# A change to a kernel

A Trainium2 kernel in raw Bass. Each change is traced through the code before it is run; then its result is given, and at the end why.

## The inputs

From the reference program:

~~~python
D_MODEL = 1024
BATCH = 1
SEQ = 256
DEPTH = 2
GRID_W = 64
NA_HEADS = 8
NA_HEAD_DIM = 64
NA_WIDTH = NA_HEADS * NA_HEAD_DIM
NA_WIN_ROWS = 8
NA_WIN_COLS = 16
NA_COL_BLOCK = NA_WIN_COLS
NA_KEY_COL_BLOCK = 2 * NA_WIN_COLS
DIFF_HEADS = 4
DIFF_HEAD_DIM = 64
DIFF_QK_WIDTH = DIFF_HEADS * 2 * DIFF_HEAD_DIM
DIFF_V_WIDTH = DIFF_HEADS * 2 * DIFF_HEAD_DIM
MLA_HEADS = 8
MLA_NOPE_DIM = 64
MLA_ROPE_DIM = 32
MLA_V_DIM = 64
MLA_Q_RANK = 384
MLA_KV_RANK = 256
MLA_WIDTH = MLA_HEADS * MLA_V_DIM
N_BRANCH = 3
BRANCH_WIDTH = 512
D_IN = 3 * NA_WIDTH + 2 * DIFF_QK_WIDTH + DIFF_V_WIDTH + MLA_Q_RANK + MLA_KV_RANK + MLA_ROPE_DIM + N_BRANCH * D_MODEL
D_FF = -(-8 * D_MODEL // (3 * 256)) * 256
ROPE_THETA = 500000.0
DIFF_ROT_DIM = DIFF_HEAD_DIM // 4
Q_BLOCK = 128
DN_ALPHA = (2 * DEPTH) ** 0.25
DN_BETA = (8 * DEPTH) ** -0.25
LN_EPS = 1e-5
RMS_EPS = 1e-6
CHUNK = 128
N_HEADS = 8
N_KV_HEADS = 2
HEAD_DIM = 64
GQA_GROUP = N_HEADS // N_KV_HEADS
SG_HEADS = 8
CONV_W = 3
def setup_inputs(seed=0):
    out = dict(first_inputs(seed))
    for name, value in second_inputs(seed + 1).items():
        if name != "x":
            out[name + "_2"] = value
    return out
def setup_inputs(seed=0):
    import zlib
    import numpy as np
    out = dict(_drawn_inputs(seed))
    spreads = {}
    factors = {'b_gate': 8.0,
     'na_rpb': 8.0,
     'diff_subln_g': 8.0,
     'mla_q_norm_g': 8.0,
     'mla_kv_norm_g': 8.0,
     'w_mla_qb': 3.157,
     'k_norm_g_2': 2.686,
     'sg_norm_g_2': 3.865,
     'conv_b_2': 3.826}
    for name, (base, spread) in spreads.items():
        noise = np.random.default_rng([zlib.crc32(name.encode()), seed]).standard_normal(out[name].shape)
        drawn = base * np.exp(spread * noise) if base else spread * noise
        out[name] = __import__('jax').numpy.asarray(drawn.astype(out[name].dtype))
    for name, factor in factors.items():
        out[name] = (out[name] * factor).astype(out[name].dtype)
    return out
~~~

## The kernel

This version passes the check below. Parts that the changes do not touch are left out, as marked.

~~~python
from contextlib import ExitStack
from collections import defaultdict, namedtuple
from itertools import chain
import math
import concourse.bass as bass
from concourse import mybir
F32 = mybir.dt.float32
F32R = mybir.dt.float32r
BF16 = mybir.dt.bfloat16
ALU = mybir.AluOpType
ACT = mybir.ActivationFunctionType
AX = mybir.AxisListType
P = 128
S = 256
D = 1024
DEPTH = 2
RING = 3
SPLIT = 4
PIECE = 2048
FF = 2816
FC = 256
NSTEP = FF // FC
NA_W, DIFF_W = 1536, 1536
MLA_Q, MLA_KV, MLA_R = 384, 256, 32
# ... lines 25 to 30 left out
C = NA_W
WINDOWS = (0, 8, 24, 32)
SBUF = (
# ... lines 34 to 43 left out
SEMS = (
# ... lines 45 to 50 left out
    "dve_step", "act_step", "pool_step",
    "moments", "rstd",
    "normed",
    "x_sq", "x_root", "qk_sq", "qk_root", "vv_sq", "vv_root", "out_sq", "out_root",
# ... lines 55 to 68 stand in the diff
        super().__init__(int)
    def up(self, name, n=1):
        self[name] += n
        return self[name]
def ffn_names(b, L, lag):
    seq = [((b, L, "up", c), (PIECE, PIECE)) for c in range(lag)]
    for c in range(lag, NSTEP):
        seq += [((b, L, "up", c), (PIECE, PIECE)), ((b, L, "dn", c - lag), (PIECE,))]
    return seq + [((b, L, "dn", c), (PIECE,)) for c in range(NSTEP - lag, NSTEP)]
def hidden_blocks(m, c):
    if c % 3 < 2:
        return [x[:, c % 3 * 2:c % 3 * 2 + 2, :] for x in (m.aTh, m.aTl)]
    return [x[:, 0:2, :] for x in (m.bTh, m.bTl)]
# ... lines 82 to 89 stand in the diff
        seq += [((1, L, "q", j), (3 * 384,)) for j in range(2)]
        seq += [((1, L, "kv", j), (2 * 512,)) for j in range(2)]
        seq += [((1, L, "b", 0, j), (PIECE,)) for j in range(2)]
        seq += [((1, L, "g", 1, j), (PIECE, PIECE)) for j in range(2)]
        seq += [((1, L, "b", 1, j), (PIECE,)) for j in range(2)]
        seq += [((1, L, "g", 2, j), (PIECE, PIECE)) for j in range(2)]
# ... lines 96 to 98 left out
    for L in range(DEPTH):
# ... lines 100 to 103 left out
def by_columns(ap):
    return ap.rearrange("p (r w c) -> p w r c", r=4, w=4)
def columns(ap):
    return ap.rearrange("p (w r c) -> p w r c", r=4, w=4)
def spread(ap, shape, axis=1):
    return ap.unsqueeze(axis).broadcast_to(shape)
def build(nc, t, out):
    first, after, call, size = {}, {}, {}, []
    for name, pieces in gemm_names():
        first[name], after[name], call[name] = len(size), len(size) + len(pieces), len(call) + 1
        size += pieces
    with ExitStack() as ctx:
        sb = [ctx.enter_context(nc.sbuf_tensor(name, shape, dt)) for name, shape, dt in SBUF]
        ps = ctx.enter_context(nc.psum_tensor("ps", [P, 8, 512], F32))
# ... lines 118 to 123 stand in the diff
        k = Kernel(nc, t, out, m, s, (s.raw0, s.raw1, s.raw2), (s.free0, s.free1, s.free2), size, first, after, call,
                   {}, [], {})
        tensor_program(k)
        sync_program(k)
# ... lines 128 to 130 left out
def sync_program(k):
    SP, t, m, s = k.nc.sync, k.t, k.m, k.s
    n = Count()
    def load_piece(src, kts, width, src2=None):
        i = n["piece"]
        slot = i % RING
        dst = m.raw[:, slot, 0:kts * width].rearrange("p (k w) -> p k w", k=kts)
        if src2 is not None:
            parts = [(dst[:, :, 0:width // 2], src), (dst[:, :, width // 2:width], src2)]
        elif kts > 1:
            h = (kts + 1) // 2
            parts = [(dst[:, 0:h], src[:, 0:h]), (dst[:, h:kts], src[:, h:kts])]
        else:
            h = width // 2
            parts = [(dst[:, :, 0:h], src[:, :, 0:h]), (dst[:, :, h:width], src[:, :, h:width])]
        if i >= RING:
            SP.wait_ge(s.w_lo, i - RING + 1)
        for d, a in parts:
            SP.dma_start(d, a).then_inc(k.raws[slot], 16)
        n.up("piece")
# ... lines 151 to 172 left out
    def out_of_psum(name):
        for th in range(2):
            bank, nth = k.bank[name, th]
            SP.wait_ge(k.free[bank], nth)
# ... lines 177 to 179 left out
    for L in range(DEPTH):
        w1 = t["w_in"][L].rearrange("(k p) n -> p k n", p=P)
        def load_cols(c0, width):
            for kt in (0, 4):
                load_piece(w1[:, kt:kt + 4, c0:c0 + width], 4, width)
        def load_gates(i):
            for j in range(2):
                load_cols(PROJ + i * D + j * 512, 512)
# ... lines 188 to 198 stand in the diff
        for w, k0 in enumerate(WINDOWS):
            for r in range(4):
                p0 = r % 2 * 64 + k0
                SP.dma_start(m.rpb[32 * r:32 * r + 32, 2 * w:2 * w + 2, :, P:S],
                             m.proj[p0:p0 + 32, r // 2, 1024:1536].rearrange("p (a b e) -> p a b e", a=2, b=2)).then_inc(s.windows_in, 16)
        load_cols(MLA_COL + MLA_Q, MLA_KV + MLA_R)
# ... lines 205 to 213 left out
        SP.dma_start(m.vec[:, 0:D], t["b_gate"][L:L + 1, 2 * D:3 * D].broadcast_to([P, D])).then_inc(s.gate_b2, 16)
# ... lines 215 to 223 left out
        SP.dma_start(m.vec[:, 0:D], t["ln1_g"][L:L + 1, :].broadcast_to([P, D])).then_inc(s.ln_in, 16)
        SP.dma_start(m.vec[:, D:2 * D], t["ln1_b"][L:L + 1, :].broadcast_to([P, D])).then_inc(s.ln_in, 16)
# ... lines 226 to 230 left out
        SP.dma_start(m.vec[:, 0:D], t["ln_g"][L + 1:L + 2, :].broadcast_to([P, D])).then_inc(s.vec, 16)
        SP.dma_start(m.vec[:, D:2 * D], t["ln_b"][L + 1:L + 2, :].broadcast_to([P, D])).then_inc(s.vec, 16)
    for L in range(DEPTH):
        w2 = t["w_in_2"][L].rearrange("(k p) n -> p k n", p=P)
        for c0 in (0, 512, VV2, U2):
# ... lines 236 to 247 left out
    for th in range(2):
# ... lines 249 to 251 left out
def pool_program(k):
    PO, t, m, s = k.nc.gpsimd, k.t, k.m, k.s
    n = Count()
    def rsqrt(sem, dst, hv, mul, eps, out=None):
        PO.wait_ge(sem, n.up(sem.name))
        PO.tensor_scalar(dst, dst, mul, eps, ALU.mult, ALU.add).then_inc(s.pool_step, 1)
        PO.wait_ge(s.pool_step, n.up("step"))
        PO.tensor_tensor(dst, dst, hv, ALU.pow).then_inc(out or s.rstd, 1)
    def rsqrt_moment(th):
        PO.wait_ge(s.moments, n.up("moments"))
        dst = m.small[:, th:th + 1]
        PO.tensor_scalar(dst, m.mv[:, th, 1:2], 1.0, LN_EPS, ALU.mult, ALU.add).then_inc(s.pool_step, 1)
        PO.wait_ge(s.pool_step, n.up("step"))
        PO.tensor_tensor(dst, dst, m.half[:, 0:1], ALU.pow).then_inc(s.rstd, 1)
    def rows(o, w):
        return m.small[:, o:o + w], m.half[:, 0:w]
    PO.wait_ge(s.init, 1)
    for th in range(2):
# ... lines 270 to 272 left out
    def rope_tables(L):
# ... lines 274 to 276 left out
        else:
            PO.dma_start(m.cw, t["conv"][0]).then_inc(s.conv_w, 16)
        for i in range(2):
            gain = m.brow[:, i * 64:i * 64 + 64].rearrange("p (a z d) -> p a z d", a=2, z=2)
            for j in range(2):
                for th in range(2):
                    angle = m.rope[:, th, 48 + 32 * j:80 + 32 * j].rearrange("p (a d) -> p a d", a=2)
                    c0 = D + 768 + i * 128 + j * 64
# ... lines 285 to 288 left out
    for L in range(DEPTH):
        PO.dma_start(m.pcol[:, 0:6], t["pcol1"][L]).then_inc(s.lay, 16)
        PO.dma_start(m.lamc[:], t["lamc"][L:L + 1, :].broadcast_to([P, 2])).then_inc(s.lay, 16)
        PO.dma_start(m.gate[:, 0, 0:256], t["lam"][L:L + 1, :].broadcast_to([P, 256])).then_inc(s.lay, 16)
        PO.wait_ge(s.lay, 64 * (L + 1))
        PO.wait_ge(s.normed, 8 * L + 4)
        PO.dma_start(m.vec[:], t["b_gate"][L:L + 1, 0:2 * D].broadcast_to([P, 2 * D])).then_inc(s.gate_b, 16)
# ... lines 296 to 298 left out
        if L + 1 < DEPTH:
            PO.wait_ge(s.negm, 24 * L + 8)
# ... lines 301 to 308 left out
    for L in range(DEPTH):
# ... lines 310 to 318 left out
        for th in range(2):
            rsqrt(s.x_sq, *rows(28 + th, 1), 1.0 / D, RMS_EPS, out=s.x_root)
        if L + 1 < DEPTH:
            PO.wait_ge(s.conv_sum, 2 * NSTEP * (L + 1))
            PO.dma_start(m.cw, t["conv"][L + 1]).then_inc(s.conv_w, 16)
def tensor_program(k):
    PE, m, s = k.nc.tensor, k.m, k.s
    ps = m.ps
    n = Count()
    def gemm(name, kts, outs, width, stat, first=True, last=True, toff=0, ths=(0, 1), parts=None, before=None):
# ... lines 329 to 334 left out
        for th in ths:
            kt = 0
            for i, c in enumerate(kts):
# ... lines 338 to 343 left out
                for j in range(c):
# ... lines 345 to 352 left out
                    for b, o in enumerate(outs(th)):
                        mm = PE.matmul(o, al, hi[:, j, b], start=False, stop=last and j == c - 1 and i == len(kts) - 1)
                    kt += 1
                    if th == 0 and i == len(kts) - 1 and j == c - 1:
                        mm.then_inc(s.th0_sum, 1)
# ... lines 358 to 364 stand in the diff
                slot, j, end = (i0 + kt // 4) % SPLIT, kt % 4, kt == 7
                before(pair, kt)
# ... lines 367 to 373 stand in the diff
                        PE.matmul(ps[:, b, 0:S], lo, m.xTh[:, kt], start=False, stop=False)
                        mm = PE.matmul(ps[:, b, 0:S], hi, m.xTl[:, kt], start=False, stop=end)
                        continue
                    if not end:
                        PE.matmul(ps[:, b, :], hi, m.xT[:, kt], start=kt == 0, stop=False)
                    mm = PE.matmul(ps[:, b, 0:S], lo, m.xTh[:, kt], start=False, stop=False)
                    if end:
                        mm = PE.matmul(ps[:, b, :], hi, m.xT[:, kt], start=False, stop=True)
                if pair == 0 and end:
                    mm.then_inc(s.th0_sum, 1)
                if pair == 1 and j == 3:
                    mm.then_inc(s.w_used, 1)
                    n.up("pieces")
# ... lines 387 to 390 left out
    xT, aT, bT = (m.xTh, m.xTl), (m.aTh, m.aTl), (m.bTh, m.bTl)
# ... lines 392 to 397 left out
        for kt in range(4):
# ... lines 399 to 401 left out
    def turn_x(th, n4, ready=None):
        if ready:
            bank, nth = k.bank[ready, th]
            PE.wait_ge(k.free[bank], nth)
# ... lines 406 to 408 left out
    def x_ready(th, kt):
        if kt in (0, 4):
# ... lines 411 to 419 left out
    def half(name, th, kts, width, stat, toff=0, before=None):
        i0, b = k.first[name], next_bank(name, th)
        o, kt = ps[:, b, 0:width], 0
        for i, count in enumerate(kts):
            hi, lo = [x[:, (i0 + i) % SPLIT, 0:count * width].rearrange("p (k w) -> p k w", k=count)
                      for x in (m.whi, m.wlo)]
            if th == 0:
                PE.wait_ge(s.w_lo, i0 + i + 1)
            for j in range(count):
                if before:
                    before(th, kt)
                ah, al = [x[:, toff + kt, th * P:(th + 1) * P] for x in stat]
                end = j == count - 1 and i == len(kts) - 1
                PE.matmul(o, ah, hi[:, j, :], start=kt == 0, stop=False)
                PE.matmul(o, ah, lo[:, j, :], start=False, stop=False)
                mm = PE.matmul(o, al, hi[:, j, :], start=False, stop=end)
                kt += 1
                if th == 0 and end:
                    mm.then_inc(s.th0_sum, 1)
                if th == 1 and j == count - 1:
                    mm.then_inc(s.w_used, 1)
                    n.up("pieces")
                if end:
                    k.halves.append((name, th))
                yield width
    def chunk(name, kts, width, stat, toff=0, before=None):
        return chain(*[half(name, th, kts, width, stat, toff, before) for th in range(2)])
    def mark(point):
        k.seen[point] = (n["pieces"], len(k.halves))
    def out_of_psum(name):
        for th in range(2):
            bank, nth = k.bank[name, th]
            PE.wait_ge(k.free[bank], nth)
    def filler(stage, steps, share):
        def fill(*point, rest=False):
            taken = 0
            while rest or taken < share:
                width = next(steps, None)
                if width is None:
                    break
                taken += width
            mark(stage + point)
        return fill
    def turn_pair(g0, g, q, kk):
        if g0 + g:
            PE.wait_ge(s.qk_out, g0 + g)
        for j, c in enumerate((q, kk)):
            for th in range(2):
                mm = PE.transpose(ps[:, 6, j * S + th * P:j * S + (th + 1) * P], m.proj[:, th, c:c + P], m.ident[:])
        mm.then_inc(s.qk_turned, 1)
    def score_pair(g0, h0, g):
        PE.wait_ge(s.qk_out, g0 + g + 1)
        if h0 + g:
            PE.wait_ge(s.exped, h0 + 2 * g)
        for th in range(2):
            for j in range(2):
                qk = m.qk[64 * j:64 * j + 64, g % 2, :]
                mm = PE.matmul(ps[:, 3 + j, th * S:(th + 1) * S], qk[:, th * P:(th + 1) * P], qk[:, S:2 * S], start=True,
# ... lines 478 to 494 stand in the diff
        PE.wait_ge(s.probs_in, p0 + i + 1)
        if p0 + i:
            PE.wait_ge(s.probs_out, p0 + i)
        for half in range(2):
            mm = PE.transpose(ps[:, 5, half * P:(half + 1) * P], m.prob[:, buf, half, 0:P], m.ident[:])
# ... lines 500 to 516 left out
        for kt in range(2):
# ... lines 518 to 524 left out
        for kt in range(2):
# ... lines 526 to 530 left out
    used, banks = [0, 0, 0], []
# ... lines 532 to 538 left out
    def bank_free(b):
        PE.wait_ge(k.free[b], used[b])
    def next_bank(name, th):
        b = banks.pop(0) if banks else n.up("halves") % 3
        if used[b]:
            PE.wait_ge(k.free[b], used[b])
# ... lines 545 to 549 left out
        for _ in range(count):
            PE.transpose(ps[:, 0, 0:P], m.ident[:], m.ident[:])
    identity_products(9)
    for L in range(DEPTH):
        def cols(*name):
            return chunk((1, L, *name), (4, 4), 512, xT)
        def branch(i, j, stat, before=None):
            return chunk((1, L, "b", i, j), (4,), 512, stat, before=before)
        if not L:
            for n4, count in ((0, 4), (1, 18)):
                turn_x(0, n4)
                identity_products(count)
        def x_ready_turn(th, kt):
            x_ready(th, kt)
# ... lines 564 to 589 stand in the diff
            fill(g, 2)
            if g:
                turn_windows(p0, 2 * g - 1, (2 * g - 1) % 4)
            fill(g, 3)
# ... lines 594 to 597 left out
        fill(5, 0, rest=True)
        g0, h0 = n.up("groups", 4) - 4, n.up("heads", 8) - 8
# ... lines 600 to 602 left out
        for i, width in enumerate(cols("g", 0, 0)):
            if i in (4, 9, 15):
                mark((1, L, "df", "pre", i))
            if i == 4:
                PE.wait_ge(s.latent_out, 2 * L + 2)
                PE.wait_ge(s.exped, h0)
# ... lines 609 to 616 left out
        def pairs_ready(m0):
            def ready(th, kt):
# ... lines 619 to 621 left out
        steps = [cols("g", 0, 1)]
# ... lines 623 to 625 left out
        fill = filler((1, L, "df"), chain(*steps), 1500)
        fill(0, 0)
        for g in range(5):
# ... lines 629 to 641 left out
            if g:
                PE.wait_ge(s.probs_out, p0 + g)
                PE.wait_ge(s.pair_out, m_na + 4)
                if y0 + g - 1:
                    PE.wait_ge(s.heads_out, y0 + g - 1)
# ... lines 647 to 652 left out
        fill(5, 0, rest=True)
        g0, h0 = n.up("groups", 8) - 8, n.up("heads", 8) - 8
        p0, m0 = n.up("probs", 8) - 8, n.up("pairs", 4) - 4
        def turn_latent(h):
            PE.wait_ge(s.qk_out, g0 + h)
# ... lines 658 to 660 left out
            mm.then_inc(s.qk_turned, 1)
        PE.wait_ge(s.rotated, 2 * L + 2)
        turn_latent(0)
        for i, width in enumerate(cols("g", 1, 0)):
# ... lines 665 to 668 left out
            if i == 11:
                PE.wait_ge(s.subln, L + 1)
                PE.wait_ge(s.exped, h0)
# ... lines 672 to 677 left out
        steps = [cols("g", 1, 1)] + [branch(1, j, bT, diff_ready) for j in range(2)] + [cols("g", 2, j) for j in range(2)]
        fill = filler((1, L, "ml"), chain(*steps), 1500)
# ... lines 680 to 703 left out
        fill(5, 0, rest=True)
        ready = pairs_ready(m0)
# ... lines 706 to 709 left out
        for width in branch(2, 0, aT, half_done):
# ... lines 711 to 721 left out
        for width in branch(2, 1, aT, half_way):
# ... lines 723 to 738 left out
        for i, (j, th, before) in enumerate(((0, 0, merged_ready), (1, 0, None), (0, 1, merged_ready), (1, 1, w_turn))):
# ... lines 740 to 750 left out
        def up(c, ths=(0, 1), parts=None, before=None):
            gemm((1, L, "up", c), (4, 4), wide((0, 1), 2 * FC), 2 * FC, xT, ths=ths, parts=parts, before=before)
        def down(c, ths=(0, 1), before=None):
            gemm((1, L, "dn", c), (2,), narrow, 512, hidden_blocks(m, c), first=c == 0, last=c == NSTEP - 1, ths=ths,
                 before=before)
# ... lines 756 to 767 left out
        up(0, before=up_turn)
# ... lines 769 to 773 left out
        for c in range(2, NSTEP):
            def ready(pair, kt):
                if c == 2 and not pair:
                    if kt == 0:
                        bank_free(2)
                    if kt == 5:
# ... lines 780 to 786 stand in the diff
                    PE.wait_ge(s.h_lo, n["h_lo"] + 1)
                down(c - 2)
        for c in range(NSTEP - 3, NSTEP):
            h_ready()
            down(c, (0,))
        down(NSTEP - 3, (1,))
        down(NSTEP - 2, (1,))
        down(NSTEP - 1, (1,), last_x_turn)
    for L in range(DEPTH):
        def x_ready_turn(th, kt):
# ... lines 797 to 799 left out
        for i, (name, kts, width, th, before) in enumerate((("q", (4, 4), 512, 0, x_ready), ("k", (8,), 256, 0, x_ready_turn),
                                                            ("q", (4, 4), 512, 1, x_ready), ("k", (8,), 256, 1, None))):
# ... lines 802 to 805 left out
        g0, h0 = n.up("groups", 4) - 4, n.up("heads", 8) - 8
        p0, m0 = n.up("probs", 8) - 8, n.up("pairs", 4) - 4
        def turn_queries(g):
            PE.wait_ge(s.qk_out, g0 + g)
# ... lines 810 to 812 left out
        for i, _ in enumerate(chunk((2, L, "vv"), (4, 4), 512, xT)):
# ... lines 814 to 817 left out
        for th in range(2):
            mm = PE.transpose(ps[:, 6, S + th * P:S + (th + 1) * P], m.proj[:, th, 512:640], m.ident[:])
        mm.then_inc(s.qk_turned, 1)
# ... lines 821 to 829 left out
        def sg_turn(gh):
            b = next_bank((2, L, "t", gh), 0)
            bank, nth = k.bank[(2, L, "m", gh), 0]
            PE.wait_ge(k.free[bank], nth)
# ... lines 834 to 840 left out
        def sg_ready(th, kt):
            if th == 0 and kt in (0, 2):
                bank, nth = k.bank[(2, L, "t", kt // 2), 0]
                PE.wait_ge(k.free[bank], nth)
        fill = filler((2, L, "at"), chain(chunk((2, L, "u"), (4, 4), 512, xT), sg_mix(0), sg_mix(1), sg_turn(0), sg_turn(1),
# ... lines 846 to 852 left out
        def turn_weights(i):
            PE.wait_ge(s.exped, h0 + i + 1)
# ... lines 855 to 862 left out
        for g in range(5):
# ... lines 864 to 868 left out
            if g < 4:
                PE.wait_ge(s.qk_out, g0 + g + 1)
                PE.wait_ge(s.exped, h0 + 2 * g)
                for th in range(2):
                    for j in range(2):
                        rows = slice(64 * j, 64 * j + 64)
                        mm = PE.matmul(ps[:, 3 + j, th * S:(th + 1) * S], m.qk[rows, g % 2, th * P:(th + 1) * P],
                                       m.qk[rows, 0, S:2 * S], start=True, stop=True)
                        if th:
                            mm.then_inc(s.scored, 1)
            if g < 3:
                turn_queries(g + 1).then_inc(s.qk_turned, 1)
            if g == 3:
                PE.wait_ge(s.pair_out, m0 + 2)
                PE.wait_ge(s.qk_out, g0 + 4)
# ... lines 884 to 901 left out
        fill(5, 1, rest=True)
# ... lines 903 to 909 left out
        for i, (j, th, before) in enumerate(((0, 0, outputs_ready), (1, 0, None), (0, 1, out_turn), (1, 1, None))):
# ... lines 911 to 928 left out
        def up(c, before=None):
            gemm((2, L, "up", c), (4, 4), wide((0, 1), 2 * FC), 2 * FC, xT, before=before)
        def up_features(c):
            def ready(pair, kt):
                if kt == 0 and c == 1 and pair:
                    PE.wait_ge(s.conv_up, 2 * NSTEP * L + 2)
                elif kt == 0 and c == 1:
                    bank_free(2)
                elif kt == 0:
# ... lines 938 to 944 stand in the diff
            gemm((2, L, "dn", c), (2,), narrow, 512, aT, first=c == 0, last=c == NSTEP - 1, toff=c % 2 * 2, ths=(th,),
                 before=before)
        def up_turn(th, kt):
# ... lines 948 to 957 left out
        up(0, before=up_turn)
# ... lines 959 to 966 left out
def scalar_program(k):
    AC, t, m, s = k.nc.scalar, k.t, k.m, k.s
    ps = m.ps
    n = Count()
    def split_to(pieces):
        while n["split"] < min(pieces, len(k.size)):
            i = n.up("split") - 1
            slot, w = i % RING, k.size[i]
            AC.wait_ge(k.raws[slot], 32 * (i // RING + 1))
            if i >= SPLIT:
                AC.wait_ge(s.w_used, i - SPLIT + 1)
            AC.activation(m.whi[:, i % SPLIT, 0:w], m.raw[:, slot, 0:w], ACT.Copy).then_inc(s.w_hi, 1)
    def split(times=1):
        split_to(n["split"] + times)
    def turn_hi_quarter(th, n4, scale=1.0):
        AC.wait_ge(s.turned, n.up("turned"))
        AC.activation(m.xTh[:, 4 * n4:4 * n4 + 4, th * P:(th + 1) * P],
                      ps[:, 4 + 2 * th + n4, :].rearrange("p (k s) -> p k s", k=4), ACT.Copy,
                      scale=scale).then_inc(s.turn_hi, 1)
# ... lines 986 to 988 left out
    def turn_hi_gains(th, n4, col):
        AC.wait_ge(s.turned, n.up("turned"))
        for kt in range(4):
            a = AC.activation(m.xTh[:, 4 * n4 + kt, th * P:(th + 1) * P], ps[:, 4 + 2 * th + n4, kt * P:(kt + 1) * P], ACT.Copy,
                              scale=m.pcol[:, col + 4 * n4 + kt:col + 4 * n4 + kt + 1])
        a.then_inc(s.turn_hi, 1)
    def wait_sum(name, th):
        if th:
            AC.wait_ge(s.w_used, k.after[name])
        else:
            AC.wait_ge(s.th0_sum, k.call[name])
    def evict(name, th):
        L, kind = name[1:3]
        bank, nth = k.bank[name, th]
        o, free = ps[:, bank, :], k.free[bank]
        root = m.small[:, th:th + 1]
        if kind in ("q", "k") and name[0] == 2:
# ... lines 1006 to 1013 left out
            AC.activation(dst, src, ACT.Square, scale=root).then_inc(free, 1)
            return
        if kind == "vv":
            v = m.proj[:, th, VV2:VV2 + 512]
            wait_sum(name, th)
            AC.activation(v, o, ACT.Gelu_apprx_tanh, scale=root).then_inc(free, 1)
            AC.wait_ge(free, nth)
            AC.activation(m.gate[:, th, 640:1152], v, ACT.Square).then_inc(s.vv_squared, 1)
        if kind == "u" and th:
            for half in range(2):
                bank, nth = k.bank[name, half]
                wait_sum(name, half)
                AC.activation(m.proj[:, half, U2:U2 + 512], ps[:, bank, :], ACT.Gelu_apprx_tanh,
                              scale=m.small[:, half:half + 1]).then_inc(k.free[bank], 1)
        if kind == "t":
            AC.wait_ge(s.turned, n.up("turned"))
            for i in range(2):
                kt = 2 * name[3] + i
                AC.activation(m.bTh[:, kt, :], o[:, i * S:(i + 1) * S], ACT.Copy,
                              scale=m.pcol[:, 4 + kt:5 + kt]).then_inc(s.turn_hi, 1)
# ... lines 1034 to 1041 stand in the diff
            q = AC.activation(m.gate[:, th, 512:512 + rank], o[:, 0:rank], ACT.Square, accum_out=m.small[:, col + th:col + th + 1])
            if th:
                q.then_inc(s.moments, 1)
            AC.activation(m.proj[:, th, c0:c0 + width], o[:, 0:width], ACT.Copy).then_inc(free, 1)
        if kind == "g":
            g = m.gate[:, th, (name[3] > 0) * D + name[4] * 512:(name[3] > 0) * D + name[4] * 512 + 512]
            AC.wait_ge(free, nth)
            AC.activation(g, g, ACT.Tanh, scale=0.5).then_inc(s.gate_tanh, 1)
        if kind == "q":
            wait_sum(name, th)
            AC.activation(m.proj[:, th, name[3] * 384:name[3] * 384 + 384], o[:, 0:384], ACT.Copy).then_inc(free, 1)
        if kind == "kv":
            c0 = 768 + name[3] * 384
            wait_sum(name, th)
            AC.activation(m.proj[:, th, c0:c0 + 384].rearrange("p (h e) -> p h e", e=96)[:, :, 0:64],
                          o.rearrange("p (h e) -> p h e", e=P)[:, :, 0:64], ACT.Copy).then_inc(s.k_out, 1)
    def catch(*point, ahead=SPLIT):
        pieces, halves = k.seen[point]
        ended = k.halves[n["halves"]:halves]
        n["halves"] = halves
        for name, th in ended:
            if name[2] != "g":
                evict(name, th)
        split_to(pieces + ahead)
        for name, th in ended:
            if name[2] == "g":
                evict(name, th)
    def exp_pair(h0, p_free, g, scale, biased=False):
        for h in (2 * g, 2 * g + 1):
            AC.wait_ge(s.negm, h0 + h + 1)
# ... lines 1072 to 1078 left out
            e.then_inc(s.exped, 1)
    def probs_out(p0, i, m_free, width=2 * S):
# ... lines 1081 to 1083 left out
        AC.activation(m.probT[:, i % 2, 0:width], ps[:, 5, 0:width], ACT.Copy).then_inc(s.probs_out, 1)
    def pair_hi(m0, g):
        AC.wait_ge(s.pairs_mixed, m0 + g + 1)
        AC.activation(m.aTh[:, g, :], ps[:, 7, (g % 2) * S:(g % 2 + 1) * S], ACT.Copy).then_inc(s.pair_hi, 1)
    def windows_hi(m0, g):
        AC.wait_ge(s.pairs_mixed, m0 + g + 1)
        AC.activation(by_columns(m.aTh[:, g, :]), columns(ps[:, 7, (g % 2) * S:(g % 2 + 1) * S]), ACT.Copy).then_inc(s.pair_hi, 1)
    def outputs_hi(kts, bank):
        AC.wait_ge(s.o_turned, n.up("o_turned"))
        for i, kt in enumerate(kts):
            a = AC.activation(m.aTh[:, kt, :], ps[:, bank, i * S:(i + 1) * S], ACT.Copy, scale=m.pcol[:, kt:kt + 1])
        a.then_inc(s.o_hi, 1)
    def blocks_hi(dst, nkt, bank0, koff=0, gain=None):
        for b in range((nkt + 1) // 2):
# ... lines 1098 to 1100 left out
            if gain is None:
                AC.activation(dst[:, koff + 2 * b:koff + 2 * b + len(kts), :], bank[:, 0:len(kts), :],
                              ACT.Copy).then_inc(s.turn_hi, 1)
            else:
                for kt in kts:
                    AC.activation(dst[:, koff + kt, :], bank[:, kt % 2, :], ACT.Copy, scale=gain(kt)).then_inc(s.turn_hi, 1)
    def out_squares(col, c0):
        for th in range(2):
# ... lines 1109 to 1111 left out
    def x_squares(th, col):
        AC.activation(m.gate[:, th, 0:D], m.x[:, th, :], ACT.Square, accum_out=m.small[:, col + th:col + th + 1]).then_inc(s.x_sq, 1)
    AC.dma_start(m.vec[:, 0:D], t["ln_g"][0:1, :].broadcast_to([P, D])).then_inc(s.vec, 16)
    AC.dma_start(m.vec[:, D:2 * D], t["ln_b"][0:1, :].broadcast_to([P, D])).then_inc(s.vec, 16)
    AC.wait_ge(s.init, 1)
    AC.activation(m.small[:, 60:61], m.half[:, 0:1], ACT.Exp)
    for L in range(DEPTH):
        if not L:
            split_to(1)
            turn_hi(0)
# ... lines 1122 to 1130 stand in the diff
            if g < 4:
                exp_pair(h0, p0 + 2 * g - 2, g, 1.0, biased=True)
            catch(1, L, "na", g, 1, ahead=0 if g else SPLIT)
            if g == 0:
# ... lines 1135 to 1150 left out
        h0, p0 = n.up("heads", 8) - 8, n.up("probs", 4) - 4
        catch(1, L, "df", 0, 0)
        for g in range(5):
# ... lines 1154 to 1161 left out
            if g:
# ... lines 1163 to 1170 left out
                y.then_inc(s.heads_out, 1)
# ... lines 1172 to 1176 left out
        h0, p0, m0 = n.up("heads", 8) - 8, n.up("probs", 8) - 8, n.up("pairs", 4) - 4
# ... lines 1178 to 1209 left out
        def up_in(c):
            AC.wait_ge(s.w_used, k.after[1, L, "up", c])
# ... lines 1212 to 1269 left out
    for L in range(DEPTH):
# ... lines 1271 to 1283 left out
        for i, ahead in ((4, SPLIT), (9, 0), (15, 0)):
            catch(2, L, "pre", i, ahead=ahead)
        h0, p0, m0 = n.up("heads", 8) - 8, n.up("probs", 8) - 8, n.up("pairs", 4) - 4
# ... lines 1287 to 1335 left out
        for th in range(2):
# ... lines 1337 to 1368 left out
        up = (2, L, "up", 0)
        for th in range(2):
# ... lines 1371 to 1374 left out
        for pair in range(2):
# ... lines 1376 to 1404 left out
def vector_program(k):
    DV, m, s = k.nc.vector, k.m, k.s
    ps = m.ps
# ... lines 1408 to 1411 left out
    def split_to(pieces):
        while n["split"] < min(pieces, len(k.size)):
            i = n.up("split") - 1
            slot, w = i % RING, k.size[i]
            DV.wait_ge(s.w_hi, i + 1)
            DV.tensor_tensor(m.wlo[:, i % SPLIT, 0:w], m.raw[:, slot, 0:w], m.whi[:, i % SPLIT, 0:w].bitcast(F32),
                             ALU.subtract).then_inc(s.w_lo, 1)
# ... lines 1419 to 1425 left out
    def apply(th, n4s=(0, 1)):
# ... lines 1427 to 1435 left out
    def turn_lo_quarter(th, n4, scale=1.0):
        h = m.xTh[:, 4 * n4:4 * n4 + 4, th * P:(th + 1) * P]
        DV.wait_ge(s.turn_hi, n.up("turn_hi"))
        DV.scalar_tensor_tensor(out=m.xTl[:, 4 * n4:4 * n4 + 4, th * P:(th + 1) * P],
                                in0=ps[:, 4 + 2 * th + n4, :].rearrange("p (k s) -> p k s", k=4), scalar=scale,
                                in1=h.bitcast(F32), op0=ALU.mult, op1=ALU.subtract).then_inc(s.turn_lo, 1)
# ... lines 1442 to 1446 left out
        for kt in range(4 * n4, 4 * n4 + 4):
# ... lines 1448 to 1452 left out
    def wait_sum(name, th):
        if th:
            DV.wait_ge(s.w_used, k.after[name])
        else:
            DV.wait_ge(s.th0_sum, k.call[name])
    def out_of_psum(name):
        for th in range(2):
            bank, nth = k.bank[name, th]
            DV.wait_ge(k.free[bank], nth)
    def evict(name, th):
        L, kind = name[1:3]
        bank, nth = k.bank[name, th]
        o, free = ps[:, bank, :], k.free[bank]
# ... lines 1466 to 1474 left out
        if kind == "t":
# ... lines 1476 to 1480 left out
            a.then_inc(free, 1)
        if kind in ("s", "a"):
# ... lines 1483 to 1485 left out
            if kind == "a":
                bank, nth = k.bank[(2, L, "s", name[3]), th]
                DV.wait_ge(k.free[bank], nth)
            DV.scalar_tensor_tensor(out=x, in0=o, scalar=m.small[:, col:col + 1], in1=x, op0=ALU.mult, op1=ALU.add).then_inc(free, 1)
# ... lines 1490 to 1493 left out
        if kind == "g":
            i, c0 = name[3], (name[3] > 0) * D + name[4] * 512
# ... lines 1496 to 1501 left out
            DV.tensor_tensor(m.gate[:, th, c0:c0 + 512], o, m.vec[:, v0:v0 + 512], ALU.add).then_inc(free, 1)
        if kind == "kv":
            c0 = 1536 + name[3] * 256
            DV.wait_ge(s.k_out, n.up("k_out"))
            DV.tensor_copy(m.proj[:, th, c0:c0 + 256].rearrange("p (h e) -> p h e", e=64),
                           o.rearrange("p (h e) -> p h e", e=P)[:, :, 64:128]).then_inc(free, 1)
        if kind == "b":
# ... lines 1509 to 1512 left out
            DV.scalar_tensor_tensor(out=g, in0=g, scalar=1.0, in1=o, op0=ALU.add, op1=ALU.mult).then_inc(free, 1)
            if i:
                both = m.gate[:, th, j * 512:j * 512 + 512]
                DV.wait_ge(free, nth)
                add = DV.tensor_tensor(both, both, g, ALU.add)
                if i == 2:
                    add.then_inc(s.merged, 1)
        if kind == "w":
            x = m.x[:, th, name[3] * 512:name[3] * 512 + 512]
            wait_sum(name, th)
            DV.scalar_tensor_tensor(out=x, in0=x, scalar=ALPHA, in1=o, op0=ALU.mult, op1=ALU.add).then_inc(free, 1)
            DV.wait_ge(free, nth)
            stats(th, name[3])
    def catch(*point, ahead=SPLIT):
        pieces, halves = k.seen[point]
        for name, th in k.halves[n["halves"]:halves]:
            evict(name, th)
        n["halves"] = halves
        split_to(pieces + ahead)
    def rotate_diff(L):
        rows = m.proj[:, :, C:C + 1024].rearrange("p t (h d) -> p t h d", d=64)
# ... lines 1534 to 1546 left out
    def rotate_latent(L, part):
# ... lines 1548 to 1557 left out
        else:
            tk = [m.gate[:, :, D + 768 + i * 16:D + 784 + i * 16] for i in range(2)]
            then(rotate(kr[:, :, 0:16], kr[:, :, 16:32], cs, sn, tk[0], tk[1]))
            DV.tensor_copy(kf[:, 0, :, 64:96], spread(kr[:, 0, :], [P, 8, 32]))
            DV.tensor_copy(kf[:, 1, :, 64:96], spread(kr[:, 1, :], [P, 8, 32])).then_inc(s.rotated, 1)
# ... lines 1563 to 1572 stand in the diff
            then(DV.tensor_reduce(m.negm[:, h % 4, 0, :], ps[:, 3 + h % 2, :].rearrange("p (t s) -> p t s", t=2), AX.X, ALU.max))
            DV.tensor_scalar(m.negm[:, h % 4, 1, :], m.negm[:, h % 4, 0, :], -scale, None, ALU.mult).then_inc(s.negm, 1)
    def biased_maxima(h0, p0, g):
        for h in (2 * g, 2 * g + 1):
            DV.wait_ge(s.scored, h0 + h + 1)
# ... lines 1578 to 1583 left out
            DV.tensor_scalar(m.negm[:, h % 4, 1, :], m.negm[:, h % 4, 0, :], -1.0, None, ALU.mult).then_inc(s.negm, 1)
    def normalise_pair(h0, g, width=S):
        DV.wait_ge(s.exped, h0 + 2 * g + 2)
# ... lines 1587 to 1592 left out
    def subtract_pair(h0, g):
        DV.wait_ge(s.exped, h0 + 2 * g + 2)
        then(DV.reciprocal(m.ri[:, 2 * g:2 * g + 2, :], m.rs[:, 2 * g:2 * g + 2, :]))
        then(DV.scalar_tensor_tensor(out=m.ri[:, 2 * g + 1, :], in0=m.ri[:, 2 * g + 1, :], scalar=m.small[:, 8:9],
                                     in1=m.rs[:, 2 * g, :], op0=ALU.mult, op1=ALU.mult))
        p1, p2 = m.prob[:, 2 * g % 4], m.prob[:, (2 * g + 1) % 4]
        for th in range(2):
# ... lines 1600 to 1606 left out
    def windows_lo(g):
        DV.wait_ge(s.pair_hi, n.up("pair_hi"))
        DV.tensor_tensor(by_columns(m.aTl[:, g, :]), columns(ps[:, 7, (g % 2) * S:(g % 2 + 1) * S]),
                         by_columns(m.aTh[:, g, :].bitcast(F32)), ALU.subtract).then_inc(s.pair_out, 1)
# ... lines 1611 to 1634 left out
        for i, kt in enumerate(kts):
            a = DV.scalar_tensor_tensor(out=m.aTl[:, kt, :], in0=ps[:, bank, i * S:(i + 1) * S], scalar=m.pcol[:, kt:kt + 1],
                                        in1=m.aTh[:, kt, :].bitcast(F32), op0=ALU.mult, op1=ALU.subtract)
        a.then_inc(s.o_lo, 1)
    DV.memset(m.half[:], -0.5).then_inc(s.init, 1)
    DV.wait_ge(s.x_in, 16)
    for n4 in range(2):
        stats(0, n4)
    for L in range(DEPTH):
        n0 = k.first[1, L, "n", 0]
        if not L:
            DV.wait_ge(s.vec, 32)
            apply(0)
            split_to(n0 + 1)
            turn_lo(0)
            split_to(n0 + 2)
            DV.wait_ge(s.x_in2, 16)
# ... lines 1652 to 1658 left out
            catch(1, L, "n", i)
        lv = m.gate[:, 0, 0:256].rearrange("p (a b d) -> p a b d", a=2, b=2)
        lp = m.gate[:, 1, 0:128].rearrange("p (a d) -> p a d", a=2)
        DV.wait_ge(s.lay, 64 * (L + 1))
# ... lines 1663 to 1679 stand in the diff
            if g == 1:
                DV.wait_ge(s.lam_exp, L + 1)
                then(DV.scalar_tensor_tensor(out=m.small[:, 8:9], in0=m.small[:, 6:7], scalar=-1.0, in1=m.small[:, 7:8],
                                             op0=ALU.mult, op1=ALU.add))
# ... lines 1684 to 1690 left out
        h0 = n.up("heads", 8) - 8
# ... lines 1692 to 1714 left out
        h0 = n.up("heads", 8) - 8
# ... lines 1716 to 1722 left out
        DV.wait_ge(s.heads_out, 4 * L + 4)
# ... lines 1724 to 1843 left out
    for L in range(DEPTH):
# ... lines 1845 to 1872 left out
        for th in range(2):
            rotate_rows(th, 512, 2, 1)
        for th in range(2):
# ... lines 1876 to 1882 left out
        h0, m0 = n.up("heads", 8) - 8, 8 * DEPTH + 4 * L
# ... lines 1884 to 1887 left out
        def queries_out(g):
# ... lines 1889 to 1891 left out
        def heads_out(g):
# ... lines 1893 to 1985 left out
        for pair in range(2):
# ... lines 1987 to 2003 left out
        for th in range(2):
# ... lines 2005 to 2031 left out
def rpb_rows(rpb):
# ... lines 2033 to 2042 left out
    keys = np.array(WINDOWS)[window][:, :, None] + np.arange(P) % 32
    a = a[:, :, (np.arange(P) % 64 // 16)[None, :, None], column[:, :, None], np.arange(P) // 32, keys]
    return a.transpose(0, 3, 1, 2, 4)
def lay_out(i):
    import numpy as np
    def cols(a):
        return a.reshape(DEPTH, -1, P).transpose(0, 2, 1)
# ... lines 2050 to 2063 left out
    cw = np.concatenate([i["conv_w_2"], i["conv_b_2"][:, None]], 1)
    cw = cw.reshape(DEPTH, 4, 2, NSTEP, 2, P)
# ... lines 2066 to 2079 left out
~~~

## The check

Each version is built for the chip and then run in the instruction-level simulator with its race detector on. The run must end, and the outputs must be finite and agree with the reference within bounds. A version can fail by a data race, a semaphore race, a deadlock, NaN or inf, wrong values, a read of memory that it has not written, or a refusal by the build. The simulator fills memory that was never written with NaN and refuses most reads of bytes that still belong to an earlier tile.

## Change 1, to the kernel above

~~~diff
--- before.py
+++ after.py
@@ -55,14 +55,14 @@
     "turned", "turn_hi", "turn_lo",
     "gate_tanh", "merged",
     "windows_in", "rotated", "subln", "lam", "lam_exp",
-    "qk_turned", "qk_out", "scored", "negm", "exped", "heads_out",
+    "features_low", "queries_out", "keys_out", "qk_turned", "qk_out", "scored", "negm", "exped", "heads_out",
     "probs_in", "probs_turned", "probs_out", "heads_mixed", "pairs_mixed", "pair_hi", "pair_out",
     "latent_out", "k_out",
     "up_in", "up_low", "up_read", "up_silu", "up_out", "hidden", "h_turned", "h_hi", "h_lo", "x_sum",
     "tables", "vv_squared", "sg_in", "sg_mixed", "o_turned", "o_hi", "o_lo", "conv_w", "conv_up", "conv_in", "conv_sum", "conv_silu", "conv_out", "conv_low", "conv_read", "conv_root",
 )
 Sems = namedtuple("Sems", SEMS)
-Tensors = namedtuple("Tensors", [n for n, _, _ in SBUF] + ["ps", "down", "cw", "sgw", "brow", "xTh", "xTl"])
+Tensors = namedtuple("Tensors", [n for n, _, _ in SBUF] + ["ps", "down", "query", "key", "low", "cw", "sgw", "brow", "xTh", "xTl"])
 Kernel = namedtuple("Kernel", "nc t out m s raws free size first after call bank halves seen")
 class Count(defaultdict):
     def __init__(self):
@@ -82,8 +82,7 @@
 def gemm_names():
     seq = []
     for L in range(DEPTH):
-        seq += [((1, L, "n", j), (PIECE, PIECE)) for j in range(3)]
-        seq += [((1, L, "d", j), (PIECE, PIECE)) for j in range(2)]
+        seq += [((1, L, *name), (PIECE, PIECE)) for name in (("n", 2), ("d", 0), ("n", 0), ("n", 1), ("d", 1))]
         seq += [((1, L, "lq"), (4 * MLA_Q,) * 2), ((1, L, "lkv"), (4 * (MLA_KV + MLA_R),) * 2)]
         seq += [((1, L, "d", 2), (PIECE, PIECE))]
         seq += [((1, L, "g", 0, j), (PIECE, PIECE)) for j in range(2)]
@@ -118,6 +117,8 @@
         named = dict(zip([n for n, _, _ in SBUF], sb))
         flat = named["rpb"][:].rearrange("p a b c -> p (a b c)")
         m = Tensors(*sb, ps, ps[:, 4:8, :].rearrange("p (t n) w -> p t (n w)", t=2),
+                    *[named["proj"][:, i, 0:4 * S].rearrange("p (g s) -> p g s", g=4) for i in range(2)],
+                    named["gate"][:, :, D:2 * D].rearrange("p i (g s) -> p i g s", g=4),
                     flat[:, 0:NSTEP * 16].rearrange("p (c f k) -> p c f k", c=NSTEP, f=4),
                     flat[:, D:2 * D].rearrange("p (h q) -> p h q", h=8), flat[:, 2 * D:2 * D + 640], named["xT"][:, :, 0, :], named["xT"][:, :, 1, :])
         s = Sems(*[ctx.enter_context(nc.semaphore(name)) for name in SEMS])
@@ -188,11 +189,11 @@
         def load_branch(i):
             for j in range(2):
                 load_block(t["w_branch"][L, i], (0, 4), j * 512, 512)
-        load_piece(w1[:, 0:4, 0:512], 4, 512)
+        load_piece(w1[:, 0:4, 1024:1536], 4, 512)
         if not L:
             SP.dma_start(m.x[:, 1, :], t["x"][0, P:S, :]).then_inc(s.x_in2, 16)
-        load_piece(w1[:, 4:8, 0:512], 4, 512)
-        for j in range(1, 5):
+        load_piece(w1[:, 4:8, 1024:1536], 4, 512)
+        for j in (3, 0, 1, 4):
             load_cols(j * 512, 512)
         load_cols(MLA_COL, MLA_Q)
         out_of_psum((1, L, "n", 2))
@@ -358,7 +359,7 @@
                     if th == 1 and j == c - 1:
                         mm.then_inc(s.w_used, 1)
                         n.up("pieces")
-    def by_features(name, before, first, joined=True):
+    def by_features(name, before, banks, joined=True):
         i0 = k.first[name]
         for pair in range(2):
             for kt in range(8):
@@ -367,7 +368,7 @@
                 if pair == 0 and j == 0:
                     PE.wait_ge(s.w_lo, i0 + kt // 4 + 1)
                 for f in (2 * pair, 2 * pair + 1):
-                    o, b = j * 2 * FC + f * P, f ^ first
+                    o, b = j * 2 * FC + f * P, banks[f]
                     hi, lo = [x[:, slot, o:o + P] for x in (m.whi, m.wlo)]
                     if not joined:
                         PE.matmul(ps[:, b, 0:S], hi, m.xTh[:, kt], start=kt == 0, stop=False)
@@ -478,17 +479,17 @@
                                stop=True)
                 if th:
                     mm.then_inc(s.scored, 1)
-    def score_windows(g0, h0, g):
-        PE.wait_ge(s.qk_out, g0 + g + 1)
+    def score_windows(h0, g, count):
+        PE.wait_ge(s.keys_out, count)
         if h0 + g:
             PE.wait_ge(s.exped, h0 + 2 * g)
         for w, k0 in enumerate(WINDOWS):
             half, b = w // 2, w % 2
             for j in range(2):
-                qk = m.qk[64 * j:64 * j + 64, g % 2, :]
-                keys = qk[:, S:2 * S].rearrange("p (r c) -> p r c", r=4)[:, :, k0:k0 + 32]
-                mm = PE.matmul(ps[64 * b:64 * b + 64, 3 + j, half * P:(half + 1) * P], qk[:, w * 64:w * 64 + 64], keys,
-                               start=True, stop=True)
+                rows = slice(64 * j, 64 * j + 64)
+                keys = m.key[rows, g, :].rearrange("p (r c) -> p r c", r=4)[:, :, k0:k0 + 32]
+                mm = PE.matmul(ps[64 * b:64 * b + 64, 3 + j, half * P:(half + 1) * P], m.query[rows, g, w * 64:w * 64 + 64],
+                               keys, start=True, stop=True)
                 if w == 3:
                     mm.then_inc(s.scored, 1)
     def turn_windows(p0, i, buf):
@@ -564,26 +565,25 @@
             if kt == 7:
                 for n4 in range(2):
                     turn_x(1, n4)
-        for i, (j, th, before) in enumerate(((0, 0, x_ready), (1, 0, x_ready_turn), (0, 1, x_ready), (1, 1, None))):
-            for width in half((1, L, "n", j), th, (4, 4), 512, xT, before=before):
+        for i, (name, th, before) in enumerate(((("n", 2), 0, x_ready), (("d", 0), 0, x_ready_turn), (("n", 2), 1, x_ready),
+                                                (("d", 0), 1, None))):
+            for width in half((1, L, *name), th, (4, 4), 512, xT, before=before):
                 pass
             mark((1, L, "n", i))
-        g0, h0 = n.up("groups", 4) - 4, n.up("heads", 8) - 8
+        def banks_read(pair, kt):
+            if kt == 0:
+                PE.wait_ge(s.queries_out, 2 * L + pair + 1)
+        by_features((1, L, "n", 0), lambda pair, kt: None, (3, 4, 5, 6))
+        by_features((1, L, "n", 1), banks_read, (3, 4, 5, 6))
+        h0 = n.up("heads", 8) - 8
         p0, m0 = n.up("probs", 8) - 8, n.up("pairs", 4) - 4
-        steps = chain(cols("n", 2), cols("d", 0), cols("d", 1), chunk((1, L, "lq"), (4, 4), MLA_Q, xT),
+        steps = chain(cols("d", 1), chunk((1, L, "lq"), (4, 4), MLA_Q, xT),
                       chunk((1, L, "lkv"), (4, 4), MLA_KV + MLA_R, xT), cols("d", 2))
-        fill = filler((1, L, "na"), steps, 2200)
-        for _ in range(2):
-            next(steps)
-        out_of_psum((1, L, "n", 0))
-        out_of_psum((1, L, "n", 1))
-        turn_pair(g0, 0, 0, 512)
+        fill = filler((1, L, "na"), steps, 1500)
         fill(0, 0)
         for g in range(5):
             if g < 4:
-                score_windows(g0, h0, g)
-            if g < 3:
-                turn_pair(g0, g + 1, P * (g + 1), 512 + P * (g + 1))
+                score_windows(h0, g, 2 * L + g // 2 + 1)
             fill(g, 1)
             if g:
                 turn_windows(p0, 2 * g - 2, (2 * g - 2) % 4)
@@ -780,7 +780,7 @@
                         h_turn(5)
                 elif c > 2 and kt == 0:
                     PE.wait_ge(s.up_read, reads + 2 * (c - 3) + pair + 1)
-            by_features((1, L, "up", c), ready, 2)
+            by_features((1, L, "up", c), ready, (2, 3, 0, 1))
             if c < end:
                 h_ready()
                 if c == 2:
@@ -938,7 +938,7 @@
                     PE.wait_ge(s.conv_read, 2 * (NSTEP - 2) * L + 2 * (c - 2) + pair + 1)
                 if c == 1 and pair == 0 and kt in (4, 6):
                     (conv_turn, root_turn)[kt // 2 - 2]()
-            by_features((2, L, "up", c), ready, 2, joined=c < NSTEP - 1)
+            by_features((2, L, "up", c), ready, (2, 3, 0, 1), joined=c < NSTEP - 1)
         def down(c, th, before=None):
             if not th:
                 PE.wait_ge(s.h_lo, n.up("h_lo"))
@@ -1034,8 +1034,7 @@
         if kind in ("n", "d"):
             c0 = name[3] * 512 + (C if kind == "d" else 0)
             wait_sum(name, th)
-            scale = 0.125 if name[2:] == ("n", 0) else 1.0
-            AC.activation(m.proj[:, th, c0:c0 + 512], o, ACT.Copy, scale=scale).then_inc(free, 1)
+            AC.activation(m.proj[:, th, c0:c0 + 512], o, ACT.Copy).then_inc(free, 1)
         if kind in ("lq", "lkv"):
             c0, width, rank, col = (MLA_COL, MLA_Q, MLA_Q, 24) if kind == "lq" else (MLA_COL + MLA_Q, MLA_KV + MLA_R, MLA_KV, 26)
             wait_sum(name, th)
@@ -1122,9 +1121,14 @@
             split_to(4)
         catch(1, L, "n", 0)
         turn_hi(1)
-        for i in (1, 2):
+        for i in (1, 2, 3):
             catch(1, L, "n", i)
-        catch(1, L, "n", 3, ahead=SPLIT - 2)
+        for i in range(2):
+            for pair in range(2):
+                wait_sum((1, L, "n", i), pair)
+                AC.activation(m.low[:, i, 2 * pair:2 * pair + 2, :], ps[:, 3 + 2 * pair:5 + 2 * pair, S:2 * S], ACT.Copy,
+                              scale=(1.0, 0.125)[i]).then_inc(s.features_low, 1)
+            split_to(k.after[1, L, "n", i] + SPLIT - i)
         h0, p0, m0 = n.up("heads", 8) - 8, n.up("probs", 8) - 8, n.up("pairs", 4) - 4
         catch(1, L, "na", 0, 0, ahead=SPLIT - 1)
         for g in range(5):
@@ -1563,10 +1567,18 @@
     def qk_out(rows, buf):
         DV.wait_ge(s.qk_turned, n.up("groups"))
         DV.tensor_copy(m.qk[0:rows, buf, :], ps[0:rows, 6, :]).then_inc(s.qk_out, 1)
-    def qk_by_columns(buf):
-        DV.wait_ge(s.qk_turned, n.up("groups"))
-        DV.tensor_copy(columns(m.qk[:, buf, 0:S]), by_columns(ps[:, 6, 0:S]))
-        DV.tensor_copy(m.qk[:, buf, S:2 * S], ps[:, 6, S:2 * S]).then_inc(s.qk_out, 1)
+    def query_pair(L, pair):
+        wait_sum((1, L, "n", 0), pair)
+        DV.wait_ge(s.features_low, 4 * L + pair + 1)
+        for g in (2 * pair, 2 * pair + 1):
+            a = DV.tensor_tensor(columns(m.query[:, g, :]), by_columns(ps[:, 3 + g, 0:S]), by_columns(m.low[:, 0, g, :]), ALU.add)
+        a.then_inc(s.queries_out, 1)
+    def key_pair(L, pair):
+        wait_sum((1, L, "n", 1), pair)
+        DV.wait_ge(s.features_low, 4 * L + pair + 3)
+        gs = slice(2 * pair, 2 * pair + 2)
+        DV.scalar_tensor_tensor(out=m.key[:, gs, :], in0=ps[:, 3 + 2 * pair:5 + 2 * pair, 0:S], scalar=0.125, in1=m.low[:, 1, gs, :],
+                                op0=ALU.mult, op1=ALU.add).then_inc(s.keys_out, 1)
     def maxima(h0, g, scale):
         for h in (2 * g, 2 * g + 1):
             DV.wait_ge(s.scored, h0 + h + 1)
@@ -1663,17 +1675,20 @@
         then(DV.tensor_tensor(lp, lv[:, :, 0, :], lv[:, :, 1, :], ALU.mult))
         DV.tensor_reduce(m.small[:, 4:6], lp, AX.X, ALU.add).then_inc(s.lam, 1)
         catch(1, L, "n", 2)
-        catch(1, L, "n", 3, ahead=SPLIT - 2)
+        catch(1, L, "n", 3)
+        for pair in range(2):
+            query_pair(L, pair)
+        split_to(k.after[1, L, "n", 0] + SPLIT)
+        for pair in range(2):
+            key_pair(L, pair)
+        split_to(k.after[1, L, "n", 1] + SPLIT - 1)
         h0, p0 = n.up("heads", 8) - 8, n.up("probs", 8) - 8
-        qk_by_columns(0)
         catch(1, L, "na", 0, 0, ahead=SPLIT - 1)
         for g in range(5):
             if g in (1, 2, 3):
                 normalise_pair(h0, g - 1, P)
             if g < 4:
                 biased_maxima(h0, p0, g)
-            if g < 3:
-                qk_by_columns((g + 1) % 2)
             catch(1, L, "na", g, 1, ahead=0 if g else SPLIT)
             if g == 3:
                 normalise_pair(h0, g, P)
~~~

### Trace

1. Inventory, in diff order.
- SEMS gains `features_low`, `queries_out`, `keys_out`. Tensors gains `query`, `key`, `low`.
- `gemm_names`: the layer now starts with n2, d0, n0, n1, d1 instead of n0, n1, n2, d0, d1.
- Views: query is `proj[:, 0, 0:1024]`, key is `proj[:, 1, 0:1024]`, low is `gate[:, :, 1024:2048]`.
- `sync_program`: the weight column loads are reordered.
- `by_features` takes a bank tuple.
- `score_windows` reads `m.query`/`m.key` and waits on `keys_out`.
- PE: the first four halves are now n2 and d0. n0 and n1 go through `by_features` on banks 3 to 6. The group count and `turn_pair` leave the NA stage, and the filler share becomes 1500.
- The two up calls pass (2, 3, 0, 1).
- `evict` loses the 0.125 scale.
- ScalarE copies the low halves and splits further ahead.
- VectorE gets `query_pair`/`key_pair` in place of `qk_by_columns`.

2. Piece order. `gemm_names` gives, for L=0: n2 pieces 0,1; d0 2,3; n0 4,5; n1 6,7; d1 8,9; lq 10,11; lkv 12,13; d2 14,15. SP loads columns 1024:1536, then j=3 (1536 = C, so d0), 0, 1, 4, then MLA_Q. The two orders agree. `k.call` is n2=1, d0=2, n0=3, n1=4. PE raises `th0_sum` in that order: two th0 halves, then pair 0 of n0 and of n1. That is consistent.

3. Feature banks. f ^ 2 for f=0..3 is 2,3,0,1, so the up calls are unchanged. For n0, feature block f lands in bank 3+f. Columns 0:S hold hi·xh + lo·xh, and S:2S hold hi·xl. `query_pair` reads `ps[:, 3 + g, 0:S]` plus low, which completes the product. The key is 0.125·hi part plus a low part already scaled by 0.125, so the lost query scale has moved to the key.

4. Does n1 overwrite banks still being read? `banks_read` waits `queries_out >= 2L + pair + 1`. The query of that pair waited `features_low >= 4L + pair + 1`, so ScalarE's read is also finished. `score_windows(h0, 0, 1)` then writes banks 3,4 after `keys_out >= 1`, and that key pair waited `features_low >= 3`. Both reads are ordered. Bank 5 is first reused by `turn_windows` after `probs_in`, which VectorE raises behind `key_pair(L, 1)`; VectorE's queue is strict FIFO by the Trainium skill's TensorE page.

5. New operands. `query_pair` has one PSUM and one SBUF tensor, and `key_pair` likewise. That respects the PSUM page's limit of one PSUM tensor input for VectorE. Feature rows 64j of group g match heads 2g and 2g+1, as in the removed transposes. The query writes and the SP windows read of `proj[..., 1024:1536]` are disjoint.

6. Removed group count. PE and VectorE both drop four groups per layer (`qk_turned` and `qk_out` lose four each), so the remaining relative counts match. For diff group 0 at L=0 `turn_pair` has no wait, but PE has already waited `keys_out >= 2` before touching bank 6.

7. Which unchanged lines still use the old first name? In `vector_program`, outside every hunk, stands `n0 = k.first[1, L, "n", 0]`. It is followed at L=0 by `apply(0)`, `split_to(n0 + 1)`, `turn_lo(0)`, `split_to(n0 + 2)`. Previously n0 was 0, so the targets were 1 and 2 pieces. By step 2, `first[1, 0, "n", 0]` is now 4, so the first call is `split_to(5)`. Hunk offsets between lines 1563 and 1663 both stand at +12 across this gap, so no hidden edit lies there.

8. Run VectorE by hand. `split_to(5)` covers i=0..4, with `DV.wait_ge(s.w_hi, i + 1)`, so it waits for `w_hi >= 5` before `turn_lo(0)`. Can ScalarE raise `w_hi` to 5? ScalarE does `split_to(1)`, `turn_hi(0)`, later `split_to(4)`. Pieces 0 to 3 need only raw data. Ring reloads need `w_lo`: piece 3 needs `w_lo >= 1`, which VectorE gives, so `w_hi` reaches 4. Piece index 4 meets `if i >= SPLIT: AC.wait_ge(s.w_used, i - SPLIT + 1)`, which is `w_used >= 1`.

9. Who raises `w_used` to 1? In `half` it is incremented only for `th == 1 and j == count - 1`, so it needs n2's th1 half. PE's order is n2 th0, d0 th0 with `x_ready_turn` calling `turn_x(1, n4)`, then n2 th1. The th1 activations need normalising by VectorE, whose th1 work (`DV.wait_ge(s.x_in2, 16)` and after) lies behind `split_to(5)`. The body of `x_ready` is left out. The printed program still has ScalarE's `catch(1, L, "n", 0)` and `turn_hi(1)` before the catch that asks for piece 4. `turn_hi(1)` needs PE's th1 transposes of normalised x.

10. Could PE slip past? Only if it used xTl and the th1 x without waiting for VectorE. `turn_lo(0)`, the first writer of xTl for th0, is itself behind the blocked wait, so running ahead would read unwritten xTl. The passing kernel must guard that read in `x_ready`. The cycle is: VectorE waits `w_hi` 5, ScalarE waits for PE products or transposes, and PE waits for VectorE's low part or normalised th1. It closes at the very start of layer 0.

11. Remaining places. ScalarE `split_to(10)` needs `w_used >= 6`, met at the end of n0, and `split_to(11)` needs 7. PE's n1 uses pieces 6,7, which the ahead=SPLIT catch would have prepared. The 1500 share gives three 512-wide steps per fill, with two chunks covered by four slots. No second fault shows in the printed lines. Bank choice in left-out lines is not visible.

12. Weighing. The banks, scales and views hold together. The stale `n0` makes VectorE wait for a fifth split before producing what PE needs to free a slot. That is certain on every schedule and comes before any new arithmetic. The forecast is a deadlock.

Verdict before the run: it deadlocks (chance of passing: 4 in 100).

### Result

The version deadlocked.

~~~text
DeadlockException: Deadlock detected!
simulate(): machine quiescent with 48 timeline(s) still parked — deadlock:
  core 0 I-11594: parked on SemWait { wait: SyncWait { sync_type: semaphore, id: 103, ant_name: Some("w_hi"), wait_mode: sem_ge_imm, wait_value: Some(5), wait_reg: None }, receive_overhead_ns: 7 }
[cut]
~~~

## Trying a fix

Steps 7 to 10 found it: `w_hi` parked at 5 is `DV.wait_ge(s.w_hi, i + 1)` for piece 4, reached through `split_to(n0 + 1)` with n0 = 4. The layer's first name is now ("n", 2), so `n0` must come from it.

~~~diff
--- before.py
+++ after.py
@@ -1654,5 +1654,5 @@
         stats(0, n4)
     for L in range(DEPTH):
-        n0 = k.first[1, L, "n", 0]
+        n0 = k.first[1, L, "n", 2]
         if not L:
             DV.wait_ge(s.vec, 32)
~~~

With `n0` 0 again at layer 0, the two calls ask for 1 and 2 pieces, so `turn_lo(0)` comes before any wait that needs `w_used`. The later targets agree on both engines: 10 pieces after n0, 11 after n1. The risks are hidden behind the early stop: a left-out user of the gate columns under `m.low`, a count that assumed four more groups, or a catch too late for the 1500 share. None shows in the printed lines. Chance of passing: 80 in 100.

The patched version passed the check.

The run confirms that one line was the whole fault: the check passed, though the patched version was not run on a chip. The patch cures the fault, adds no wait, and gives up no part of the change. Plain targets of 1 and 2 pieces would give the two printed layer 0 calls the same order; whether left-out lines of `vector_program` also use `n0` cannot be seen. The forecast's doubts about left-out gate columns, counts and catches came to nothing in the simulator.

## Why change 1 failed

The rule comes from the code: no engine may wait for a piece whose slot cannot be freed until that engine's own later work is done, be it directly or through other engines. With `SPLIT` at 4, a fifth piece needs a release, and the first release needs the second half of x, whose VectorE work follows the call. Before the change n0 was the layer's first name, so its index was 0 at layer 0. A chip would hang too, since these are real semaphore waits (not run).

The trace in hindsight. The forecast was right, and by the real cause. Steps 7 and 8 decided it, and both hold: the stale `n0` asks for a fifth piece before the first release. Step 10 inferred the guard in `x_ready`, whose body is left out. Step 4 took it that VectorE raises `probs_in`, also unprinted. Step 11's doubt about banks chosen in left-out lines is settled for the simulator: the patched version differs from the failing one in one line and passes. The trace named no second fault, and the run showed none.

To carry over. When a change reorders the entries of a table such as `gemm_names`, look up every index taken from it in untouched code, and recompute the waits that use it against the number of slots that can be filled before the first release.
